# A change to a kernel

A Trainium2 kernel in raw Bass. Each change is traced through the code before it is run; then its result is given, and at the end why.

## The inputs

From the reference program:

~~~python
D_MODEL = 1024
BATCH = 1
SEQ = 512
DEPTH = 1
HEAD_DIM = 64
D_MIX = D_MODEL
RG_WIDTH = 3 * D_MIX // 8
HG_WIDTH = 3 * D_MIX // 8
SC_WIDTH = D_MIX - RG_WIDTH - HG_WIDTH
RG_HEADS = RG_WIDTH // HEAD_DIM
HG_HEADS = HG_WIDTH // HEAD_DIM
RG_CONV = 4
SC_CONV = 3
FFN_CONV = 3
RG_C = 8.0
HG_CHUNK = 64
D_FF = 2816
PLE_DIM = 256
EPS = 1e-6
PROJ_SIZES = [RG_WIDTH, RG_WIDTH,
              HG_WIDTH, HG_WIDTH, HG_WIDTH, HG_WIDTH,
              SC_WIDTH, SC_WIDTH, SC_WIDTH]
N_PROJ = sum(PROJ_SIZES)
PROJ_SPLITS = [int(s) for s in np.cumsum(PROJ_SIZES)[:-1]]
CHUNK = 64
Q_BLOCK = 128
NORM_EPS = 1e-6
MLA_HEADS = 8
MLA_Q_RANK = 384
MLA_KV_RANK = 256
MLA_NOPE = 64
MLA_ROPE = 32
MLA_QK_DIM = MLA_NOPE + MLA_ROPE
MLA_V = 64
ROPE_THETA = 10000.0
FOX_HEADS = 8
FOX_HEAD_DIM = 64
FOX_WIDTH = FOX_HEADS * FOX_HEAD_DIM
SSM_HEADS = 16
SSM_HEAD_DIM = 64
SSM_INNER = SSM_HEADS * SSM_HEAD_DIM
SSM_GROUPS = 2
SSM_STATE = 128
SSM_CONV = 4
N_BRANCH = 3
def setup_inputs(seed=0):
    out = dict(first_inputs(seed))
    for name, value in second_inputs(seed + 1).items():
        if name != "x":
            out[name + "_2"] = value
    return out
def setup_inputs(seed=0):
    import zlib
    import numpy as np
    out = dict(_drawn_inputs(seed))
    spreads = {}
    factors = {'rg_b_r': 8.0,
     'rg_b_i': 8.0,
     'mix_out_gain': 3.052,
     'norm_ffn_gain': 3.954,
     'norm_mix_g_2': 3.354,
     'b_gate_2': 8.0,
     'mla_q_norm_g_2': 8.0,
     'mla_kv_norm_g_2': 8.0,
     'mla_q_gain_2': 8.0,
     'mla_k_gain_2': 8.0,
     'fox_q_gain_2': 8.0,
     'fox_k_gain_2': 8.0,
     'ssm_conv_b_2': 22.966,
     'ssm_D_2': 200.0,
     'ssm_norm_g_2': 18.958,
     'norm_ffn_g_2': 12.221,
     'ffn_conv_b_2': 23.913}
    for name, (base, spread) in spreads.items():
        noise = np.random.default_rng([zlib.crc32(name.encode()), seed]).standard_normal(out[name].shape)
        drawn = base * np.exp(spread * noise) if base else spread * noise
        out[name] = __import__('jax').numpy.asarray(drawn.astype(out[name].dtype))
    for name, factor in factors.items():
        out[name] = (out[name] * factor).astype(out[name].dtype)
    return out
~~~

## The kernel

This version passes the check below. Parts that the changes do not touch are left out, as marked.

~~~python
from contextlib import ExitStack
import numpy as np
import concourse.bass as bass
from concourse import mybir
F32 = mybir.dt.float32
F32R = mybir.dt.float32r
I32 = mybir.dt.int32
ACT = mybir.ActivationFunctionType
ALU = mybir.AluOpType
AX = mybir.AxisListType.X
P = 128
S = 512
NT = S // P
D = 1024
KD = D // P
# ... lines 16 to 19 left out
RG, HG, SC = 3, 3, 2
A_U, A_GATE, B_Q, B_F, B_V, B_G, C_B, C_C, C_V = 0, 3, 6, 9, 12, 15, 18, 20, 22
N_PROJ = 24
# ... lines 23 to 47 left out
PARAM_ROWS = [
# ... lines 49 to 58 left out
    for tile, name, rows, first in PARAM_ROWS:
# ... lines 60 to 62 left out
PCOL, PUSED = param_columns()
def pc(name, first=0):
    return PCOL[name, first]
# ... lines 66 to 85 left out
LEVELS = 7
# ... lines 87 to 111 left out
X_IN, X_WOUT1, X_DOWN1, X_PLE, X_WOUT2, X_DOWN2 = 0, 8, 16, 24, 32, 40
# ... lines 113 to 118 left out
def build(nc, dram, out):
    ctx = ExitStack()
    with ctx:
# ... lines 122 to 130 left out
        X = fixed("X", [P, KD, S])
# ... lines 132 to 134 left out
        HHI = fixed("HHI", [P, KD, S], F32R)
        HLO = fixed("HLO", [P, KD, S], F32R)
        IDENT = fixed("IDENT", [P, P])
# ... lines 138 to 145 left out
        PRM = fixed("PRM", [P, 5 * P])
        EPSC = fixed("EPSC", [P, 1])
        CNEG = fixed("CNEG", [P, 2, RG])
        LOWB = fixed("LOWB", [P, 2, HG])
        SOFT = fixed("SOFT", [P, 4, RG])
# ... lines 151 to 160 left out
        NRM = at("NRM", 0, [P, KD, S])
        PROWS = at("PROWS", 16, [P, 5, P])
        XTOK = at("XTOK", 20, [P, NT, D])
        Z = at("Z", 0, [P, N_PROJ, S])
        YP = at("YP", 48, [P, KD, S])
        HMASK = at("HMASK", 64, [P, LEVELS + 1, P], I32)
        WR = at("WR", 68, [P, RG, P])
        WI = at("WI", 69.5, [P, RG, P])
        RR = at("RR", 71, [P, RG, S])
        IG = at("IG", 77, [P, RG, S])
        TH = at("TH", 83, [P, RG, S])
        AD = at("AD", 89, [P, RG, S])
        MSCR = at("MSCR", 71, [P, 10, P])
        MSCRI = at("MSCRI", 77, [P, 2, P], I32)
# ... lines 175 to 197 left out
        OTOK = at("OTOK", 16, [P, NT, D])
# ... lines 199 to 275 left out
        PS = ctx.enter_context(nc.psum_tensor("PS", [P, 8, S], F32))
# ... lines 277 to 279 left out
        n_sq, n_ms, n_r, n_h, n_hi, n_lo = (sem(f"n_{x}") for x in "sq ms r h hi lo".split())
        s_x, n_sum = sem("s_x"), sem("n_sum")
        s_const, s_mask, s_zeroed, s_params, s_pt, s_ptc, s_setup_a, s_setup_v = (
            sem(x) for x in "s_const s_mask s_zeroed s_params s_pt s_ptc s_setup_a s_setup_v".split())
        s_xin, s_xt, s_small = sem("s_xin"), sem("s_xt"), sem("s_small")
# ... lines 285 to 296 left out
        def rows(w):
            return w.rearrange("o (k p) n -> p (o k) n", p=P)
        block = ctx.enter_context(nc.Block())
        @block.sync
        def _(sp):
            def load(t, slot, kts, cols, src):
                if not isinstance(t, int) or t >= 2:
                    sp.wait_ge(s_lo, t - 1)
                half = kts // 2
                for k in (slice(0, half), slice(half, kts)):
                    sp.dma_start(wtile(WRAW, slot, kts, cols)[:, k, :], src[:, k, :]).then_inc(s_raw[slot], 16)
            def columns(name, w, at=0, skip=0):
                t0 = TILE0[name]
                with sp.Fori(skip // 2, TILES[name] // 2) as i:
                    for j in range(2):
                        col = sp.snap(i * 512 + (at + j * 256))
                        load(i * 2 + (t0 + j), (t0 + j) % 2, KD, 256, w[:, :, bass.ds(col, 256)])
            def ffn(n):
                up, down = rows(dram["ffn_w_up" + SUFFIX[n]]), rows(dram["ffn_w_down" + SUFFIX[n]])
                t0 = TILE0[f"up{n}"]
                with sp.Fori(0, NF // 2) as i:
                    for j in range(2):
                        col = sp.snap(i * 256 + j * DFF)
                        load(i * 2 + (t0 + j), (t0 + j) % 2, KD, 256, up[:, :, bass.ds(col, 256)])
                t0 = TILE0[f"down{n}"]
                with sp.Fori(0, 2) as i:
                    for half in range(2):
                        for part, (k0, kts) in enumerate(DOWN_PARTS):
# ... lines 325 to 330 stand in the diff
                if name in ("rg_b_r", "rg_b_i"):
                    form, sizes = "o (c a) d -> (o c) (a d)", {"a": 2}
# ... lines 333 to 344 stand in the diff
                                 dram[name].rearrange("o (c a) d e -> a d (o c) e", a=2)[h]).then_inc(s_small, 16)
            sp.wait_ge(s_signs, 1)
            one_column = "o d -> d o"
            for to, name in ((SMB[32:40, 0:1], "fox_b_f_2"), (SMB[64:80, 0:1], "ssm_dt_bias_2"), (SMB[64:80, 2:3], "ssm_A_log_2"),
                             (QKG[0:64, 0:1], "fox_q_gain_2"), (QKG[64:128, 0:1], "fox_q_gain_2"),
                             (QKG[0:64, 1:2], "fox_k_gain_2"), (QKG[64:128, 1:2], "fox_k_gain_2"),
                             (QKG[0:QK, 2:3], "mla_q_gain_2"), (QKG[0:QK, 3:4], "mla_k_gain_2")):
                sp.dma_start(to, dram[name].rearrange(one_column)).then_inc(s_small, 16)
            for h in range(2):
                with nc.allow_non_contiguous_dma("16 words in all"):
                    sp.dma_start(DSKIP[h * HD:(h + 1) * HD, :],
                                 dram["ssm_D_2"].rearrange("o (c h) -> h o c", h=2)[h].broadcast_to([HD, KD])
                                 ).then_inc(s_small, 16)
            sp.dma_start(INVF[NOPE:QK, :], dram["inv_freq"]).then_inc(s_small, 16)
            columns("proj1", w_in, skip=2)
            columns("wout1", rows(dram["w_out"]))
            ffn(1)
            for q in range(NT):
                sp.dma_start(PTOK[:, q, :], dram["p"][0, 0, q * P:(q + 1) * P, :]).then_inc(e_p, 16)
            t = TILE0["pleproj"]
            load(t, t % 2, 2, D, rows(dram["ple_w_proj"]))
            columns("plegate", rows(dram["ple_w_gate"]))
            w_in2 = rows(dram["w_in_2"])
            t = TILE0["small"]
            sp.wait_ge(s_lo, t - 1)
            small = wtile(WRAW, t % 2, KD, SMALL_W)
            sp.dma_start(small[:, :, ROPE:64], w_in2[:, :, COL_F:COL_F + 32]).then_inc(s_fcols, 16)
            sp.wait_ge(s_fcols, 16)
            sp.dma_start(small[:, :, 0:ROPE], w_in2[:, :, COL_KROPE:COL_KROPE + ROPE]).then_inc(s_raw[t % 2], 16)
            sp.dma_start(small[:, :, 64:80], w_in2[:, :, COL_DT:COL_DT + 16]).then_inc(s_raw[t % 2], 16)
# ... lines 375 to 379 left out
            for j, width in enumerate((256, 256, 128)):
                load(t + j, (t + j) % 2, KD, width, w_in2[:, :, j * 256:j * 256 + width])
            uq, ukv = rows(dram["mla_w_uq_2"]), rows(dram["mla_w_ukv_2"])
            t0 = TILE0["mlahead"]
            with sp.Fori(0, 2) as i:
                for j in range(2):
                    t, slot = i * 2 + (t0 + j), (t0 + j) % 2
                    q_col, kv_col = sp.snap(i * 384 + j * 192), sp.snap(i * 512 + j * 256)
                    t_free = sp.snap(t - 1)
                    sp.wait_ge(s_lo, t_free)
                    sp.dma_start(wtile(WRAW, slot, 3, 192), uq[:, :, bass.ds(q_col, 192)]).then_inc(s_raw[slot], 16)
                    sp.dma_start(wtile(WRAW, slot, 2, 256, offset=576), ukv[:, :, bass.ds(kv_col, 256)]
                                 ).then_inc(s_raw[slot], 16)
            br_mla, br_fox, br_ssm = (rows(dram[f"w_br_{n}_2"]) for n in ("mla", "fox", "ssm"))
            t0 = TILE0["merge"]
            with sp.Fori(1, 3) as i:
                for pair in range(2):
                    col = sp.snap(i * 512 + (pair * 256 - 512))
                    for j, b in ((0, 0), (1, 1), (2, None), (3, 2), (4, None)):
                        n = t0 + 5 * pair + j
                        t, slot = i * 10 + (n - 10), n % 2
                        if b is not None:
                            gate_col = sp.snap(i * 512 + (COL_GATE + b * D + pair * 256 - 512))
                            load(t, slot, KD, 256, w_in2[:, :, bass.ds(gate_col, 256)])
                        elif j == 4:
                            load(t, slot, KD, 256, br_ssm[:, :, bass.ds(col, 256)])
                        else:
                            sp.wait_ge(s_lo, t - 1)
                            for k, w in enumerate((br_mla, br_fox)):
                                sp.dma_start(wtile(WRAW, slot, 4, 256, offset=k * 1024), w[:, :, bass.ds(col, 256)]
                                             ).then_inc(s_raw[slot], 16)
            columns("wout2", rows(dram["w_out_2"]))
            ffn(2)
            for q in range(NT):
                sp.wait_ge(s_oc, q + 1)
                sp.wait_ge(s_oa, q + 1)
                sp.dma_start(out[0, q * P:(q + 1) * P, :], OTOK[:, q, :]).then_inc(s_out, 16)
            sp.wait_ge(s_out, 16 * NT)
        @block.gpsimd
        def _(pool):
            def select(t, pattern, fill, op=ALU.is_ge, cm=1, base=0):
# ... lines 421 to 424 left out
            pool.drain().then_inc(s_zeroed, 1)
# ... lines 426 to 430 left out
            for t, v in ((IDENT, 0.0), (ONES, 1.0), (BONES, 0.0), (TRI, 1.0), (CAUSAL, 0.0), (CHUNKED, 0.0),
                         (RESET, 1.0), (EPSC, EPS)):
                pool.memset(t[:], v)
            pool.iota(MSCRI[:, 0, :], pattern=[[1, P]], base=0, channel_multiplier=0)
            pool.iota(MSCRI[:, 1, :], pattern=[[0, P]], base=0, channel_multiplier=1)
            pool.drain()
            select(IDENT[:], [[-1, P]], 1.0, op=ALU.not_equal)
# ... lines 438 to 445 left out
            pool.drain().then_inc(s_const, 1)
            pool.wait_ge(s_mask, 1)
            select(MSCR[:, 9, :], [[1, P]], 4096.0, cm=-1).then_inc(s_mask, 1)
            def sum_squares(name, first):
                pool.wait_ge(n_h, NORM_BASE[name])
                pool.wait_ge(s_x, first + 1)
                pool.tensor_tensor(R[:], X[:, 0, :], X[:, 0, :], ALU.mult)
                with pool.Fori(0, KD - 1) as i:
                    xc = X[:, bass.ds(i + 1, 1), :]
                    pool.wait_ge(s_x, i + (first + 2))
                    pool.tensor_tensor(LNT[:].unsqueeze(1), xc, xc, ALU.mult)
                    pool.drain()
                    pool.tensor_tensor(R[:], R[:], LNT[:], ALU.add)
# ... lines 459 to 463 left out
            pool.dma_start(POSI[NOPE:QK, :], dram["positions_2"].broadcast_to([ROPE, S])).then_inc(s_pos, 16)
# ... lines 465 to 478 left out
            pool.wait_ge(n_lo, LO_BEFORE["ssm"] + KD)
# ... lines 480 to 511 left out
        def _(act):
# ... lines 513 to 521 left out
            def norm(name, src, ready, scratch, width, to=None):
                use, first, n = NORM_USE[name], NORM_BASE[name], NORM_N[name]
                if first:
                    act.wait_ge(n_h, first)
                    act.wait_ge(n_lo, LO_BEFORE[name])
                act.preload_act_table_set(LOG_EXP)
                for c in range(0 if name in STREAMED else n):
                    act.wait_ge(*ready(c))
                    act.activation(scratch[:, c, :], src(c), ACT.Square).then_inc(n_sq, 1)
                act.wait_ge(n_ms, use + 1)
                act.activation(LNT[:], PS[:, 4, :], ACT.Ln, bias=EPSC[:, 0:1], scale=1.0 / width)
                act.drain()
                act.activation(R[:], LNT[:], ACT.Exp, scale=-0.5).then_inc(n_r, 1)
                if to is not None:
                    for c in range(n):
                        act.wait_ge(n_h, first + c + 1)
                        act.activation(to[:, c, :], scratch[:, c, :], ACT.Copy).then_inc(n_hi, 1)
            def evacuate(name, to, func=ACT.Copy, part=None):
                t0, c0 = TILE0[name], CHUNK0[name]
                with act.Fori(*(part or (0, TILES[name] // 2))) as i:
                    for j in range(2):
                        hi_in_loop(i, 2, t0 + j + 1)
                        for m in range(2):
                            c = 2 * j + m
                            bank = (c0 + c) % 4
                            act.wait_ge(s_chunk, i * 4 + (c0 + c + 1))
                            act.activation(to[:, bass.ds(i * 4 + c, 1), :], PS[:, bank:bank + 1, :], func
                                           ).then_inc(s_bank_free, 1)
# ... lines 550 to 553 left out
            def ffn(n):
                t0, c0, tap, first = TILE0[f"up{n}"], CHUNK0[f"up{n}"], FFN_TAP[n][2], (n - 1) * NF
                bias = pc("ffn_conv_b_2")
                with act.Fori(0, NF // 2) as i:
                    def newest(c, acc, chunk):
                        act.wait_ge(s_chunk, i * 4 + (c0 + c + 1))
                        act.activation(acc, PS[:, (c0 + c) % 4, :], ACT.Identity,
                                       bias=PRM[:, bass.ds(chunk + bias, 1)] if n == 2 else 0.0,
                                       scale=PRM[:, bass.ds(chunk + tap, 1)]).then_inc(f_acc, 1)
# ... lines 563 to 565 left out
                    hi_in_loop(i, 2, t0 + 2)
                    for m in range(2):
                        act.wait_ge(f_tap, i * 4 + (2 * first + m + 1))
                        act.activation(FG[:, m, :], FG[:, m, :], ACT.Silu).then_inc(f_silu, 1)
                    for m in range(2):
                        newest(2 + m, FU[:, m, :], i * 2 + (NF + m))
                    for m in range(2):
                        act.wait_ge(f_prod, i * 2 + (first + m + 1))
                        act.activation(FHI[:, bass.ds(i * 2 + m, 1), :], FU[:, m:m + 1, :], ACT.Copy).then_inc(f_hi, 1)
                    act.wait_ge(f_lo, i * 2 + (first + 2))
                t0 = TILE0[f"down{n}"]
                if n == 1:
                    split_ahead("down1", 6)
                else:
                    for t in range(t0 + 1, t0 + TILES["down2"]):
# ... lines 581 to 595 stand in the diff
                                      bias=PRM[:, pc("rg_b_r") + c:pc("rg_b_r") + c + 1])
            last.then_inc(rg_act, 1)
            evacuate("proj1", Z, part=(3, 4))
            act.wait_ge(rg_pe, RG_PE["i_gate"])
            for c in range(RG):
                last = act.activation(IG[:, c, :], PS[:, 4 + c, :], ACT.Sigmoid,
                                      bias=PRM[:, pc("rg_b_i") + c:pc("rg_b_i") + c + 1])
            last.then_inc(rg_act, 1)
            act.drain()
            for c in range(RG):
                act.activation(TH[:, c, :], RR[:, c, :], ACT.Tanh, scale=CNEG[:, 0, c:c + 1])
                act.activation(AD[:, c, :], RR[:, c, :], ACT.Exp, scale=CNEG[:, 0, c:c + 1])
                last = act.activation(Z[:, A_U + c, :], RR[:, c, :], ACT.Exp, scale=CNEG[:, 1, c:c + 1])
            last.then_inc(rg_act, 1)
            evacuate("proj1", Z, part=(4, 5))
            act.wait_ge(rg_dve, RG_DVE["b2"])
            act.activation(TH[:], TH[:], ACT.Sqrt, scale=-1.0).then_inc(rg_act, 1)
            act.activation(Z[:, A_GATE:A_GATE + RG, :], Z[:, A_GATE:A_GATE + RG, :], ACT.Gelu_apprx_tanh
                           ).then_inc(rg_act, 1)
            evacuate("proj1", Z, part=(5, 6))
            act.wait_ge(rg_dve, RG_DVE["gated"])
            with act.Fori(0, HG) as i:
# ... lines 618 to 621 left out
                act.activation(HG_[:], Z[:, bass.ds(i + B_F, 1), :], ACT.Sigmoid)
                act.activation(HQ[:], Z[:, bass.ds(i + B_Q, 1), :], ACT.Silu)
                act.activation(HVS[:], Z[:, bass.ds(i + B_V, 1), :], ACT.Copy).then_inc(hg_act, 1)
# ... lines 625 to 627 left out
                for b in range(LEVELS):
# ... lines 629 to 639 left out
                act.activation(YP[:, bass.ds(i + RG, 1), :], PS[:, 3:4, :], ACT.Copy).then_inc(hg_act, 1)
            act.activation(Z[:, B_G:B_G + HG, :], Z[:, B_G:B_G + HG, :], ACT.Silu).then_inc(hn_g, 1)
# ... lines 642 to 651 left out
            for c in range(KD):
                act.wait_ge(hn_y, c + 1)
                act.activation(HHI[:, c, :], YP[:, c, :], ACT.Copy).then_inc(hn_hi, 1)
            split_ahead("wout1", 2)
            norm("ffn1", lambda c: X[:, c, :], lambda c: (s_x, X_WOUT1 + c + 1), NRM, D, HHI)
            ffn(1)
            for c in range(KD):
                act.wait_ge(s_x, X_DOWN1 + c + 1)
                act.activation(HHI[:, c, :], X[:, c, :], ACT.Copy).then_inc(e_hi, 1)
# ... lines 661 to 669 left out
            for c in range(KD):
# ... lines 671 to 673 left out
                if c >= 2:
                    act.wait_ge(s_x, X_PLE + c - 1)
                act.activation(PG[:, c % 2, :], PS[:, (c0 + c) % 4, :], ACT.Sigmoid).then_inc(s_bank_free, 1)
                act.drain().then_inc(e_g, 1)
            norm("final", lambda c: X[:, c, :], lambda c: (s_x, X_PLE + c + 1), NRM, D)
            norm("mix2", lambda c: X[:, c, :], lambda c: (n_h, NORM_BASE["mix2"]), NRM, D, HHI)
# ... lines 680 to 692 left out
            w, b = pc("ssm_conv_w_2") + 3 * NXBC, pc("ssm_conv_b_2")
            with act.Fori(0, 3) as i:
                for j in range(2):
                    hi_in_loop(i, 2, t0 + j + 1)
                    for m in range(2):
# ... lines 698 to 700 left out
                        act.activation(XBC[:, bass.ds(i * 4 + c, 1), :], PS[:, bank:bank + 1, :], ACT.Identity,
                                       bias=PRM[:, bass.ds(i * 4 + (b + c), 1)], scale=PRM[:, bass.ds(i * 4 + (w + c), 1)]
# ... lines 703 to 728 left out
            norm("ssm", lambda c: XBC[:, c, :], lambda c: (ss_dve, SS_DVE["y1"]), NS, SSM, YSHI)
# ... lines 730 to 794 left out
            norm("mlaq", lambda c: CR[:, c, :], lambda c: (s_chunk, c0 + 5), NC, MLA_Q, CQHI)
            norm("mlakv", lambda c: CR[:, 3 + c, :], lambda c: (s_chunk, c0 + 5), NC, MLA_KV, CQHI[:, 3:5, :])
            act.wait_ge(n_lo, LO_BEFORE["ffn2"])
# ... lines 798 to 835 left out
            t0, c0, gate = TILE0["merge"], CHUNK0["merge"], pc("b_gate_2")
            with act.Fori(0, 2) as i:
                for pair in range(2):
                    t, c, chunk = t0 + 5 * pair, c0 + 12 * pair, 2 * pair
                    act.wait_ge(g_lo, i * 4 + (chunk + 1))
                    def sigmoids(branch, to, first):
                        for m in range(2):
                            n = c + first + m
                            act.wait_ge(s_chunk, i * 24 + (n + 1))
                            act.activation(to[:, m, :], PS[:, n % 4, :], ACT.Sigmoid,
                                           bias=PRM[:, bass.ds(i * 4 + (gate + branch * KD + chunk + m), 1)]
# ... lines 847 to 862 left out
            norm("ffn2", lambda c: X[:, c, :], lambda c: (s_x, X_WOUT2 + c + 1), NRM, D, HHI)
# ... lines 864 to 868 left out
        def _(dve):
            def lo(t, slot):
                dve.wait_ge(s_hi, t + 1)
                dve.tensor_tensor(WLO[:, slot, :], WRAW[:, slot, :], f32(WHI[:, slot, :]), ALU.subtract
                                  ).then_inc(s_lo, 1)
            def add_lo(to, a, hi_part):
                return dve.tensor_tensor(to, a, f32(hi_part), ALU.subtract)
            def stt(out, in0, scalar, in1, op0=ALU.mult, op1=ALU.mult):
                return dve.scalar_tensor_tensor(out=out, in0=in0, scalar=scalar, in1=in1, op0=op0, op1=op1)
            def norm(name, src, gain, scratch, hi_to=None, lo_to=None, out=None):
                use, n = NORM_USE[name], NORM_N[name]
                dve.wait_ge(n_r, use + 1)
                def low(c):
                    dve.wait_ge(n_hi, LO_BEFORE[name] + c + 1)
                    add_lo(lo_to[:, c, :], scratch[:, c, :], hi_to[:, c, :]).then_inc(n_lo, 1)
                for c in range(n):
                    to = scratch[:, c, :] if out is None else out(c)
                    stt(to, src(c), PRM[:, gain + c:gain + c + 1], R[:]).then_inc(n_h, 1)
                    if lo_to is not None and c:
                        low(c - 1)
                if lo_to is not None:
                    low(n - 1)
            def lo_only(name, per, part=None):
                t0 = TILE0[name]
                with dve.Fori(*(part or (0, TILES[name] // per))) as i:
                    for j in range(per):
                        lo(i * per + (t0 + j + 1), (t0 + j + 1) % 2)
            def add_to_residual(name, loops, per, ends, last=False):
                t0, c0 = TILE0[name], CHUNK0[name]
                def body(i, offset=0, skip_last=False):
                    done = 0
                    for j in range(per):
                        if not (skip_last and j == per - 1):
                            lo(i * per + (t0 + j + 1), (t0 + j + 1) % 2)
                        if j in ends:
                            for _ in range(2):
                                bank = (c0 + done) % 4
                                xc = X[:, bass.ds(i * 4 + done, 1), :]
                                dve.wait_ge(s_chunk, i * 4 + (c0 + done + 1))
                                dve.tensor_tensor(xc, xc, PS[:, bank:bank + 1, :], ALU.add).then_inc(s_bank_free, 1)
                                dve.drain().then_inc(s_x, 1)
# ... lines 910 to 914 left out
            def ffn(n):
                t0, c0, first = TILE0[f"up{n}"], CHUNK0[f"up{n}"], (n - 1) * NF
                with dve.Fori(0, NF // 2) as i:
                    def taps(c, acc, chunk):
                        bank = (c0 + c) % 4
                        dve.wait_ge(f_acc, i * 4 + (2 * first + c + 1))
                        stt(acc[:, 1:], PS[:, bank, 0:S - 1], PRM[:, bass.ds(chunk + FFN_TAP[n][1], 1)], acc[:, 1:],
                            op1=ALU.add)
                        dve.drain()
                        stt(acc[:, 2:], PS[:, bank, 0:S - 2], PRM[:, bass.ds(chunk + FFN_TAP[n][0], 1)], acc[:, 2:],
                            op1=ALU.add).then_inc(s_bank_free, 1)
# ... lines 926 to 939 left out
            def log1p_of(e, s2, p, rd):
                dve.tensor_scalar(rd, e, 2.0, None, ALU.add)
                dve.drain()
                dve.reciprocal(rd, rd)
                dve.drain()
                dve.tensor_tensor(e, e, rd, ALU.mult)
                dve.drain()
                dve.tensor_tensor(s2, e, e, ALU.mult)
                dve.drain()
                dve.tensor_scalar(p, s2, 1.0 / 17, None, ALU.mult)
                dve.drain()
                for k in (15, 13, 11, 9, 7, 5, 3):
                    stt(p, p, 1.0 / k, s2, op0=ALU.add)
                    dve.drain()
                stt(p, p, 1.0, e, op0=ALU.add)
# ... lines 955 to 999 stand in the diff
            U = YP[:, 0:RG, :]
            w = pc("rg_conv_w")
            for c in range(RG):
                dve.tensor_scalar(U[:, c, :], Z[:, A_U + c, :], PRM[:, w + 3 * RG + c:w + 3 * RG + c + 1],
                                  PRM[:, pc("rg_conv_b") + c:pc("rg_conv_b") + c + 1], ALU.mult, ALU.add)
            for back in (1, 2, 3):
                dve.drain()
                k = w + (3 - back) * RG
# ... lines 1008 to 1018 stand in the diff
            dve.tensor_tensor(IG[:], IG[:], TH[:], ALU.mult)
            dve.drain()
            for c in range(RG):
                dve.tensor_tensor_scan(U[:, c, :], AD[:, c, :], IG[:, c, :], 0.0, ALU.mult, ALU.add)
            dve.drain().then_inc(rg_dve, 1)
            dve.wait_ge(s_bank_free, 4 + CHUNK0["wout1"])
            cv, acc = Z[:, C_C:C_C + SC, :], Z[:, C_V:C_V + SC, :]
            dve.tensor_tensor(cv, cv, acc, ALU.mult)
            dve.drain()
            w = pc("sc_conv_w")
            for c in range(SC):
                dve.tensor_scalar(acc[:, c, :], cv[:, c, :], PRM[:, w + 2 * SC + c:w + 2 * SC + c + 1], None, ALU.mult)
            for back in (1, 2):
                dve.drain()
                k = w + (2 - back) * SC
                for c in range(SC):
                    stt(acc[:, c, back:], cv[:, c, 0:S - back], PRM[:, k + c:k + c + 1], acc[:, c, back:], op1=ALU.add)
            dve.drain()
            dve.tensor_tensor(YP[:, RG + HG:KD, :], acc, Z[:, C_B:C_B + SC, :], ALU.mult)
            dve.drain().then_inc(sc_done, 1)
            dve.wait_ge(rg_act, RG_ACT["gelus"])
            dve.tensor_tensor(U, U, Z[:, A_GATE:A_GATE + RG, :], ALU.mult)
            dve.memset(HS[:], 0.0)
            dve.drain().then_inc(rg_dve, 1)
            with dve.Fori(0, HG) as i:
# ... lines 1044 to 1050 left out
                def level_exponents(b):
# ... lines 1052 to 1054 left out
                    dve.tensor_tensor(d_even, mid, even, ALU.subtract)
                    dve.tensor_tensor(d_odd, odd, mid, ALU.subtract)
# ... lines 1057 to 1066 left out
                def take(level):
                    for h in range(2):
                        dve.copy_predicated(
                            out=HST[:, h, :].rearrange("p (q n) -> p q n", n=P),
                            mask=HMASK[:, level, :].unsqueeze(1).broadcast_to([P, NT, P]),
# ... lines 1072 to 1076 left out
                dve.tensor_scalar(HG_[:], HG_[:], LOWB[:, 1, bass.ds(i, 1)], LOWB[:, 0, bass.ds(i, 1)], ALU.mult, ALU.add)
                dve.drain()
                dve.tensor_scalar(HK[:], HG_[:], -1.0, 1.0, ALU.mult, ALU.add)
                dve.drain().then_inc(hg_dve, 1)
                act("logf")
                dve.tensor_tensor_scan(HG_[:], RESET[:], HG_[:], 0.0, ALU.mult, ALU.add)
                dve.drain()
                for b in range(LEVELS + 1):
                    if b < LEVELS:
# ... lines 1086 to 1090 left out
                pe(f"g{LEVELS - 1}")
                gv = HG_[:].rearrange("p (q n) -> p q n", n=P)
                dve.tensor_tensor(HKD[:].rearrange("p (q n) -> p q n", n=P), gv[:, :, P - 1:P].broadcast_to([P, NT, P]), gv,
                                  ALU.subtract)
                dve.drain().then_inc(hg_dve, 1)
                take(LEVELS - 1)
                act("decays")
                pe(f"g{LEVELS}")
# ... lines 1099 to 1101 left out
                take(LEVELS)
                pe("states")
                for q in range(3):
                    for h in range(2):
# ... lines 1106 to 1109 left out
                        else:
                            stt(HS[b, q, b], HS[b, q - 1, b], HEGL[b, q:q + 1], new, op1=ALU.add)
                    dve.drain()
                dve.drain().then_inc(hg_dve, 1)
            for c in range(KD):
                dve.wait_ge(hn_r, c // 4 + 1)
                g = pc("mix_out_gain") + c
                stt(YP[:, c, :], YP[:, c, :], PRM[:, g:g + 1], SQ1[:, c, :])
                if RG <= c < RG + HG:
                    dve.wait_ge(hn_g, 1)
                    dve.drain()
                    dve.tensor_tensor(YP[:, c, :], YP[:, c, :], Z[:, B_G + c - RG, :], ALU.mult)
                dve.drain().then_inc(hn_y, 1)
                if c:
                    dve.wait_ge(hn_hi, c)
                    add_lo(HLO[:, c - 1, :], YP[:, c - 1, :], HHI[:, c - 1, :])
            dve.wait_ge(hn_hi, KD)
            add_lo(HLO[:, KD - 1, :], YP[:, KD - 1, :], HHI[:, KD - 1, :]).then_inc(hn_lo, 1)
            add_to_residual("wout1", 2, 2, (0, 1))
            norm("ffn1", lambda c: X[:, c, :], pc("norm_ffn_gain"), NRM, HHI, HLO)
            ffn(1)
            for c in range(KD):
                dve.wait_ge(e_hi, c + 1)
                add_lo(HLO[:, c, :], X[:, c, :], HHI[:, c, :]).then_inc(e_lo, 1)
# ... lines 1134 to 1138 left out
            for c in range(KD):
# ... lines 1140 to 1145 left out
                dve.tensor_tensor(X[:, c, :], X[:, c, :], PG[:, c % 2, :], ALU.add)
                dve.drain().then_inc(s_x, 1)
            norm("final", lambda c: X[:, c, :], pc("final_norm_gain"), NRM, out=lambda c: X[:, c, :])
            norm("mix2", lambda c: X[:, c, :], pc("norm_mix_g_2"), NRM, HHI, HLO)
# ... lines 1150 to 1156 left out
            dve.tensor_scalar(SMT[small, 0, :], SMC[small, :], SMB[small, 0:1], SMB[small, 1:2], ALU.add, ALU.mult)
            dve.drain().then_inc(ss_dve, 1)
            t0, c0, w = TILE0["xbc"], CHUNK0["xbc"], pc("ssm_conv_w_2")
            with dve.Fori(0, 3) as i:
                for j in range(2):
                    lo(i * 2 + (t0 + j + 1), (t0 + j + 1) % 2)
                    for m in range(2):
                        c = 2 * j + m
                        dve.wait_ge(x_acc, i * 4 + (c + 1))
                        for back in (1, 2, 3):
                            acc = XBC[:, bass.ds(i * 4 + c, 1), back:]
                            bank = (c0 + c) % 4
                            last = stt(acc, PS[:, bank:bank + 1, 0:S - back],
                                       PRM[:, bass.ds(i * 4 + (w + (3 - back) * NXBC + c), 1)], acc, op1=ALU.add)
# ... lines 1171 to 1176 left out
            log1p_of(SMT[small, 1, :], SMT[small, 2, :], SMT[small, 3, :], SMT[small, 4, :])
            lo(t0 + 2, (t0 + 2) % 2)
            stt(SMT[small, 0, :], SMT[small, 0, :], 0.0, SMT[small, 3, :], ALU.max, ALU.add)
# ... lines 1180 to 1184 left out
            dve.tensor_tensor_scan(CUM[32:64, :], ONES[32:64, 0:1].broadcast_to([32, S]), SMT[32:64, 2, :], 0.0, ALU.mult, ALU.add)
            dve.tensor_tensor_scan(CUM[decay_rows, :], RESET[decay_rows, :], SMT[decay_rows, 2, :], 0.0, ALU.mult, ALU.add)
# ... lines 1187 to 1190 left out
            dve.tensor_tensor(SMT[decay_rows, 3, :].rearrange("p (q n) -> p q n", n=P),
                              by_tile[:, :, P - 1:P].broadcast_to([16, NT, P]), by_tile, ALU.subtract)
# ... lines 1193 to 1267 left out
            def output(u, at, col):
                dve.wait_ge(a_pv, at(u + 1))
                dve.reciprocal(NMX[:, 2, u:u + 1], NMX[:, 1, u:u + 1])
# ... lines 1271 to 1309 left out
            norm("mlaq", lambda c: CR[:, c, :], pc("mla_q_norm_g_2"), NC, CQHI, CQLO)
            norm("mlakv", lambda c: CR[:, 3 + c, :], pc("mla_kv_norm_g_2"), NC, CQHI[:, 3:5, :], CQLO[:, 3:5, :])
            half, rope = ROPE // 2, slice(NOPE, QK)
            for n in range(2):
                dve.tensor_scalar(SW[rope, n, 0:half], IDENT[rope, NOPE + half:QK], -1.0, QKG[rope, 2 + n:3 + n], ALU.mult, ALU.mult)
                dve.tensor_scalar(SW[rope, n, half:ROPE], IDENT[rope, NOPE:NOPE + half], QKG[rope, 2 + n:3 + n], None, ALU.mult)
# ... lines 1316 to 1324 left out
            dve.tensor_scalar(n, n, ROUNDING, None, ALU.add)
            dve.drain()
            dve.tensor_scalar(n, n, ROUNDING, None, ALU.subtract)
            dve.drain()
            for part in TWO_PI_PARTS:
                stt(ang, n, -part, ang, op1=ALU.add)
# ... lines 1331 to 1333 left out
            stt(cos, t, np.pi / 2, ang, ALU.add, ALU.add)
# ... lines 1335 to 1345 left out
            dve.tensor_tensor(KROT[rope, :], KROT[rope, :], MR[rope, :], ALU.add)
# ... lines 1347 to 1349 left out
            with dve.Fori(0, 2) as i:
                for j in range(2):
                    lo(i * 2 + (t0 + j + 1), (t0 + j + 1) % 2)
                    for hh in range(2):
# ... lines 1354 to 1361 left out
                        dve.tensor_tensor(QR[rope, hh, :], QR[rope, hh, :], MR[rope, :], ALU.add)
# ... lines 1363 to 1370 left out
            with dve.Fori(0, 2) as i:
                for pair in range(2):
                    t, c, chunk = t0 + 5 * pair, c0 + 12 * pair, 2 * pair
                    def gated(gate, to, first):
# ... lines 1375 to 1380 left out
                        if first != 4:
                            dve.tensor_tensor(GA[:], GA[:], GB[:], ALU.add)
# ... lines 1383 to 1395 left out
            norm("ffn2", lambda c: X[:, c, :], pc("norm_ffn_g_2"), NRM, HHI, HLO)
# ... lines 1397 to 1401 left out
        def _(pe):
            def mm(out, lhsT, rhs, start=True, stop=True):
                return pe.matmul(out, lhsT, rhs, start=start, stop=stop)
            def exact(out, w_hi, w_lo, r_hi, r_lo, kts, start=True, stop=True, opening=False, ready=None):
                for k in range(kts):
                    if ready is not None:
                        pe.wait_ge(n_lo, ready + k + 1)
# ... lines 1409 to 1419 left out
            def columns(name, rhs, norm=None, part=None):
                ready = None if norm is None else LO_BEFORE[norm]
                t0, c0 = TILE0[name], CHUNK0[name]
                with pe.Fori(*(part or (0, TILES[name] // 2))) as i:
# ... lines 1424 to 1430 left out
            def down(name):
                t0, c0 = TILE0[name], CHUNK0[name]
                with pe.Fori(0, 2) as i:
                    for half in range(2):
                        for part, (k0, kts) in enumerate(DOWN_PARTS):
                            j = 3 * half + part
                            pe.wait_ge(s_lo, i * 6 + (t0 + j + 1))
                            for m in range(2):
                                c = 2 * half + m
                                if part == 0:
                                    pe.wait_ge(s_bank_free, i * 4 + (c0 + c + 1))
                                last = exact(PS[:, (c0 + c) % 4, :], *weights((t0 + j) % 2, kts, 256, m * P),
                                             *moving(FHI, FLO, k0), kts, start=part == 0, stop=part == 2,
                                             opening=m == 0)
                                if part == 2:
                                    last.then_inc(s_chunk, 1)
            def norm(name, scratch):
                use, first, n = NORM_USE[name], SQ_BASE[name], NORM_N[name]
                if use:
                    pe.wait_ge(n_r, use)
                if name in STREAMED:
                    pe.wait_ge(n_sum, STREAMED.index(name) + 1)
                    last = mm(PS[:, 4, :], ONES[:], R[:])
                else:
                    for c in range(n):
                        pe.wait_ge(n_sq, first + c + 1)
# ... lines 1457 to 1468 stand in the diff
                    pe.wait_ge(s_x, c - 3)
# ... lines 1470 to 1475 stand in the diff
            pe.wait_ge(rg_dve, RG_DVE["u"])
            for c in range(RG):
                last = mm(PS[:, 4 + c, :], WR[:, c, :], YP[:, c, :])
            last.then_inc(rg_pe, 1)
            columns("proj1", (HHI, HLO), part=(3, 4))
            pe.wait_ge(rg_act, RG_ACT["r_sigmoid"])
            for c in range(RG):
                last = mm(PS[:, 4 + c, :], WI[:, c, :], YP[:, c, :])
            last.then_inc(rg_pe, 1)
            columns("proj1", (HHI, HLO), part=(4, 6))
            pe.wait_ge(rg_act, RG_ACT["sigmoids"])
            pe.wait_ge(s_bank_free, 4 + CHUNK0["wout1"])
            with pe.Fori(0, HG) as i:
                def act(name):
                    pe.wait_ge(hg_act, i * len(HG_ACT) + HG_ACT[name])
                def dve(name):
                    pe.wait_ge(hg_dve, i * len(HG_DVE) + HG_DVE[name])
                for level in range(LEVELS + 1):
# ... lines 1494 to 1504 left out
                for q in range(NT):
                    cols = slice(q * P, (q + 1) * P)
                    pe.transpose(PS[:, 0, cols], HVS[:, cols], IDENT[:])
                    last = pe.transpose(PS[:, 1, cols], HKD[:, cols], IDENT[:])
# ... lines 1509 to 1530 left out
            columns("wout1", (HHI, HLO))
            norm("ffn1", NRM)
            columns("up1", (HHI, HLO), "ffn1")
# ... lines 1534 to 1536 left out
            for k in range(PLE // P):
                for q in range(NT):
                    last = pe.transpose(PS[:, 6 + k, q * P:(q + 1) * P], PTOK[:, q, k * P:(k + 1) * P], IDENT[:])
# ... lines 1540 to 1543 left out
            for c in range(KD):
                pe.wait_ge(s_bank_free, c0 + c + 1)
                exact(PS[:, (c0 + c) % 4, :], *weights(t0 % 2, 2, D, c * P), *moving(PHI, PLO), 2,
                      opening=c == 0).then_inc(s_chunk, 1)
            pe.wait_ge(e_lo, KD)
            columns("plegate", (HHI, HLO))
            norm("final", NRM)
            norm("mix2", NRM)
# ... lines 1552 to 1554 left out
            exact(PS[0:SMALL_W, c % 4, :], *weights(t % 2, KD, SMALL_W, 0, width=SMALL_W), *moving(HHI, HLO), KD,
                  opening=True, ready=LO_BEFORE["mix2"]).then_inc(s_chunk, 1)
            columns("xbc", (HHI, HLO))
            columns("z", (HHI, HLO))
# ... lines 1559 to 1561 left out
            for q in range(NT):
                cols = slice(q * P, (q + 1) * P)
                last = pe.transpose(PS[:, 0, cols], PACK[:, cols], IDENT[:])
            last.then_inc(ss_pe, 1)
            pe.wait_ge(ss_act, SS_ACT["silu"])
            for g in range(2):
                if g:
                    pe.wait_ge(ss_dve, SS_DVE["y0"])
                for q in range(NT):
                    cols = slice(q * P, (q + 1) * P)
                    for j in range(4):
                        pe.transpose(PS[:, 4 + q, j * P:(j + 1) * P], XBC[:, 4 * g + j, cols], IDENT[:])
                    pe.transpose(PS[:, 1, cols], XBC[:, 8 + g, cols], IDENT[:])
# ... lines 1575 to 1594 left out
                for q in range(NT):
                    for j in range(4):
                        last = pe.transpose(PS[:, 4 + j, q * P:(q + 1) * P], YT[:, q, j * P:(j + 1) * P], IDENT[:])
                last.then_inc(ss_pe, 1)
            norm("ssm", NS)
            def attention(k_rows, slot, at, values):
# ... lines 1601 to 1616 left out
                for u in range(8):
# ... lines 1618 to 1620 left out
                    for kb in range(u % 4 + 1):
                        last = pe.transpose(PS[:, 4 + u % 2, kb * P:(kb + 1) * P], PR[:, u % 2, kb * P:(kb + 1) * P], IDENT[:])
# ... lines 1623 to 1629 left out
            def heads_out():
                for c in range(4):
                    for q in range(NT):
                        last = pe.transpose(PS[:, 4 + c, q * P:(q + 1) * P], OH[:, q, c * P:(c + 1) * P], IDENT[:])
                    last.then_inc(o_t, 1)
            t0, c0 = TILE0["foxqk"], CHUNK0["foxqk"]
            with pe.Fori(0, 2) as i:
# ... lines 1637 to 1641 left out
                for j in range(2):
                    pe.wait_ge(s_lo, i * 2 + (t0 + j + 1))
                    for m in range(2):
                        c = 2 * j + m
                        pe.wait_ge(s_bank_free, i * 4 + (c0 + c + 1))
                        exact(PS[:, (c0 + c) % 4, :], *weights((t0 + j) % 2, KD, 256, m * P), *moving(HHI, HLO), KD,
# ... lines 1648 to 1652 left out
            for half in range(2):
# ... lines 1654 to 1656 left out
                for tc in range(NT):
                    c, cols = c0 + 4 * half + tc, slice(tc * P, (tc + 1) * P)
                    pe.wait_ge(s_bank_free, c + 1)
                    exact(PS[:, c % 4, 0:256], lambda k: HHI[:, k, cols], lambda k: HLO[:, k, cols], w_hi, w_lo, KD,
# ... lines 1661 to 1687 left out
            pe.wait_ge(n_lo, LO_BEFORE["ffn2"])
# ... lines 1689 to 1753 left out
            pe.wait_ge(s_x, X_DOWN2 + KD)
# ... lines 1755 to 1759 left out
def kernel(**inputs):
# ... lines 1761 to 1765 left out
    dram = {name: nc.dram_tensor(name, a.shape, mybir.dt.from_np(a.dtype), kind="ExternalInput").ap()
# ... lines 1767 to 1771 left out
~~~

## The check

Each version is built for the chip and then run in the instruction-level simulator with its race detector on. The run must end, and the outputs must be finite and agree with the reference within bounds. A version can fail by a data race, a semaphore race, a deadlock, NaN or inf, wrong values, a read of memory that it has not written, or a refusal by the build. The simulator fills memory that was never written with NaN and refuses most reads of bytes that still belong to an earlier tile.

## Change 1, to the kernel above

~~~diff
--- before.py
+++ after.py
@@ -325,6 +325,12 @@
                             j = 3 * half + part
                             col = sp.snap(i * 512 + half * 256)
                             load(i * 6 + (t0 + j), (t0 + j) % 2, kts, 256, down[:, k0:k0 + kts, bass.ds(col, 256)])
+            for q in range(NT):
+                sp.dma_start(XTOK[:, q, :], dram["x"][0, q * P:(q + 1) * P, :]).then_inc(s_xin, 16)
+            w_in = rows(dram["w_in"])
+            sp.wait_ge(s_zeroed, 1)
+            for t in range(2):
+                load(t, t, KD, 256, w_in[:, :, t * 256:(t + 1) * 256])
             for tile, name, n, first in PARAM_ROWS:
                 a = dram[name]
                 form, sizes = {1: "(r p) -> r p", 2: "o (c p) -> (o c) p", 3: "o k (c p) -> (o k c) p"}[len(a.shape)], {"p": P}
@@ -333,12 +339,6 @@
                 row = pc(name, first) - tile * P
                 sp.dma_start(PROWS[row:row + n, tile, :], a.rearrange(form, **sizes)[first:first + n, :]
                              ).then_inc(s_params, 16)
-            for q in range(NT):
-                sp.dma_start(XTOK[:, q, :], dram["x"][0, q * P:(q + 1) * P, :]).then_inc(s_xin, 16)
-            w_in = rows(dram["w_in"])
-            sp.wait_ge(s_zeroed, 1)
-            for t in range(2):
-                load(t, t, KD, 256, w_in[:, :, t * 256:(t + 1) * 256])
             for h in range(2):
                 for to, name in ((WR, "rg_w_r"), (WI, "rg_w_i")):
                     sp.dma_start(to[h * HD:(h + 1) * HD, :, h * HD:(h + 1) * HD],
@@ -581,15 +581,15 @@
                         hi_at(t)
             act.wait_ge(s_const, 1)
             hi_at(0)
-            act.wait_ge(s_ptc, 5)
+            norm("mix1", lambda c: X[:, c, :], lambda c: (s_x, X_IN + c + 1), NRM, D, HHI)
+            act.wait_ge(n_lo, KD)
+            evacuate("proj1", Z, part=(0, 2))
             act.activation(SOFT[:, 0, :], PRM[:, pc("rg_lambda"):pc("rg_lambda") + RG], ACT.Abs)
             act.drain()
             act.activation(SOFT[:, 0, :], SOFT[:, 0, :], ACT.Exp, scale=-1.0).then_inc(s_setup_a, 1)
             act.wait_ge(s_setup_v, 1)
             act.activation(LOWB[:, 0, :], LOWB[:, 1, :], ACT.Exp).then_inc(s_setup_a, 1)
-            norm("mix1", lambda c: X[:, c, :], lambda c: (s_x, X_IN + c + 1), NRM, D, HHI)
-            act.wait_ge(n_lo, KD)
-            evacuate("proj1", Z, part=(0, 3))
+            evacuate("proj1", Z, part=(2, 3))
             act.wait_ge(rg_pe, RG_PE["r_gate"])
             for c in range(RG):
                 last = act.activation(RR[:, c, :], PS[:, 4 + c, :], ACT.Sigmoid,
@@ -955,45 +955,14 @@
                 dve.drain()
                 dve.tensor_scalar(p, p, 2.0, None, ALU.mult)
                 dve.drain()
+            for c in range(KD):
+                dve.wait_ge(s_xt, c + 1)
+                dve.tensor_copy(X[:, c, :], PS[:, c % 4, :]).then_inc(s_x, 1)
             for tile in range(5):
                 dve.wait_ge(s_pt, tile + 1)
                 dve.tensor_copy(PRM[:, tile * P:tile * P + PUSED[tile]], PS[:, 5 + tile % 2, 0:PUSED[tile]]
                                 ).then_inc(s_ptc, 1)
-            for c in range(KD):
-                dve.wait_ge(s_xt, c + 1)
-                dve.tensor_copy(X[:, c, :], PS[:, c % 4, :]).then_inc(s_x, 1)
-            lam = PRM[:, pc("rg_lambda"):pc("rg_lambda") + RG]
-            dve.wait_ge(s_setup_a, 1)
-            log1p_of(SOFT[:, 0, :], SOFT[:, 1, :], SOFT[:, 2, :], SOFT[:, 3, :])
-            dve.tensor_scalar(SOFT[:, 0, :], lam, -1.0, 0.0, ALU.mult, ALU.max)
-            dve.drain()
-            dve.tensor_tensor(SOFT[:, 0, :], SOFT[:, 0, :], SOFT[:, 2, :], ALU.add)
-            dve.drain()
-            dve.tensor_scalar(CNEG[:, 0, :], SOFT[:, 0, :], -8.0, None, ALU.mult)
-            dve.tensor_scalar(CNEG[:, 1, :], SOFT[:, 0, :], -16.0, None, ALU.mult)
-            low = PRM[:, pc("hg_lower_bounds"):pc("hg_lower_bounds") + HG]
-            dve.tensor_tensor(LOWB[:, 1, :], low, low, ALU.subtract)
-            dve.drain().then_inc(s_setup_v, 1)
-            dve.wait_ge(s_setup_a, 2)
-            dve.reciprocal(SOFT[:, 1, :], LOWB[:, 0, :])
-            dve.drain()
-            dve.tensor_tensor(SOFT[:, 1, :], SOFT[:, 1, :], LOWB[:, 0, :], ALU.mult)
-            dve.drain()
-            dve.tensor_tensor(LOWB[:, 0, :], SOFT[:, 1, :], SOFT[:, 1, :], ALU.subtract)
-            dve.drain()
-            dve.tensor_scalar(LOWB[:, 1, :], LOWB[:, 0, :], -1.0, 1.0, ALU.mult, ALU.add)
             lo(0, 0)
-            dve.wait_ge(s_const, 1)
-            dve.tensor_tensor(MSCRI[:, 0, :], MSCRI[:, 0, :], MSCRI[:, 1, :], ALU.bitwise_xor)
-            dve.drain()
-            dve.tensor_copy(MSCR[:, 9, :], MSCRI[:, 0, :]).then_inc(s_mask, 1)
-            dve.wait_ge(s_mask, 2)
-            for b in range(LEVELS + 1):
-                dve.tensor_scalar(MSCR[:, b, :], MSCR[:, 9, :], float(2 ** b), None, ALU.is_ge)
-            dve.tensor_scalar(HMASK[:, 0, :], MSCR[:, 9, :], 0.0, None, ALU.is_equal)
-            dve.drain()
-            for b in range(LEVELS):
-                dve.tensor_tensor(HMASK[:, 1 + b, :], MSCR[:, b, :], MSCR[:, b + 1, :], ALU.subtract)
             norm("mix1", lambda c: X[:, c, :], pc("norm_mix_gain"), NRM, HHI, HLO)
             lo_only("proj1", 2, (0, 2))
             dve.wait_ge(s_bank_free, 4 + CHUNK0["proj1"] + 2 * RG)
@@ -1008,11 +977,42 @@
                 for c in range(RG):
                     stt(U[:, c, back:], Z[:, A_U + c, 0:S - back], PRM[:, k + c:k + c + 1], U[:, c, back:], op1=ALU.add)
             dve.drain().then_inc(rg_dve, 1)
+            lam = PRM[:, pc("rg_lambda"):pc("rg_lambda") + RG]
+            dve.wait_ge(s_setup_a, 1)
+            log1p_of(SOFT[:, 0, :], SOFT[:, 1, :], SOFT[:, 2, :], SOFT[:, 3, :])
+            dve.tensor_scalar(SOFT[:, 0, :], lam, -1.0, 0.0, ALU.mult, ALU.max)
+            dve.drain()
+            dve.tensor_tensor(SOFT[:, 0, :], SOFT[:, 0, :], SOFT[:, 2, :], ALU.add)
+            dve.drain()
+            dve.tensor_scalar(CNEG[:, 0, :], SOFT[:, 0, :], -8.0, None, ALU.mult)
+            dve.tensor_scalar(CNEG[:, 1, :], SOFT[:, 0, :], -16.0, None, ALU.mult)
+            low = PRM[:, pc("hg_lower_bounds"):pc("hg_lower_bounds") + HG]
+            dve.tensor_tensor(LOWB[:, 1, :], low, low, ALU.subtract)
+            dve.drain().then_inc(s_setup_v, 1)
+            dve.wait_ge(s_setup_a, 2)
+            dve.reciprocal(SOFT[:, 1, :], LOWB[:, 0, :])
+            dve.drain()
+            dve.tensor_tensor(SOFT[:, 1, :], SOFT[:, 1, :], LOWB[:, 0, :], ALU.mult)
+            dve.drain()
+            dve.tensor_tensor(LOWB[:, 0, :], SOFT[:, 1, :], SOFT[:, 1, :], ALU.subtract)
+            dve.drain()
+            dve.tensor_scalar(LOWB[:, 1, :], LOWB[:, 0, :], -1.0, 1.0, ALU.mult, ALU.add)
             lo_only("proj1", 2, (2, 5))
             dve.wait_ge(rg_act, RG_ACT["exps"])
             stt(TH[:], Z[:, A_U:A_U + RG, :], 1.0, TH[:], op0=ALU.add)
             dve.drain().then_inc(rg_dve, 1)
             lo_only("proj1", 2, (5, 6))
+            dve.wait_ge(s_const, 1)
+            dve.tensor_tensor(MSCRI[:, 0, :], MSCRI[:, 0, :], MSCRI[:, 1, :], ALU.bitwise_xor)
+            dve.drain()
+            dve.tensor_copy(MSCR[:, 9, :], MSCRI[:, 0, :]).then_inc(s_mask, 1)
+            dve.wait_ge(s_mask, 2)
+            for b in range(LEVELS + 1):
+                dve.tensor_scalar(MSCR[:, b, :], MSCR[:, 9, :], float(2 ** b), None, ALU.is_ge)
+            dve.tensor_scalar(HMASK[:, 0, :], MSCR[:, 9, :], 0.0, None, ALU.is_equal)
+            dve.drain()
+            for b in range(LEVELS):
+                dve.tensor_tensor(HMASK[:, 1 + b, :], MSCR[:, b, :], MSCR[:, b + 1, :], ALU.subtract)
             dve.tensor_tensor(IG[:], IG[:], U, ALU.mult)
             dve.drain()
             dve.wait_ge(rg_act, RG_ACT["beta"])
@@ -1457,12 +1457,6 @@
                         last = mm(PS[:, 4, :], ONES[:], scratch[:, c, :], start=c == 0, stop=c == n - 1)
                 last.then_inc(n_ms, 1)
             pe.wait_ge(s_const, 1)
-            pe.wait_ge(s_params, 16 * len(PARAM_ROWS))
-            for tile in range(5):
-                if tile >= 2:
-                    pe.wait_ge(s_ptc, tile - 1)
-                n = PUSED[tile]
-                pe.transpose(PS[:, 5 + tile % 2, 0:n], PROWS[0:n, tile, :], IDENT[0:n, 0:n]).then_inc(s_pt, 1)
             pe.wait_ge(s_xin, 16 * NT)
             for c in range(KD):
                 if c >= 4:
@@ -1470,6 +1464,12 @@
                 for q in range(NT):
                     last = pe.transpose(PS[:, c % 4, q * P:(q + 1) * P], XTOK[:, q, c * P:(c + 1) * P], IDENT[:])
                 last.then_inc(s_xt, 1)
+            pe.wait_ge(s_params, 16 * len(PARAM_ROWS))
+            for tile in range(5):
+                if tile >= 2:
+                    pe.wait_ge(s_ptc, tile - 1)
+                n = PUSED[tile]
+                pe.transpose(PS[:, 5 + tile % 2, 0:n], PROWS[0:n, tile, :], IDENT[0:n, 0:n]).then_inc(s_pt, 1)
             norm("mix1", NRM)
             columns("proj1", (HHI, HLO), "mix1", (0, 3))
             pe.wait_ge(s_small, SMALL_LOADS)
~~~

### Trace

1. Hunks in order.
   - SP: `XTOK` loads (`s_xin`), the `s_zeroed` wait and weight loads 0 and 1 (`s_raw`) move ahead of the `PROWS` loads (`s_params`).
   - ACT: `wait_ge(s_ptc, 5)` goes. `SOFT`/`LOWB` exponentials (`s_setup_a`, `s_setup_v`) move between proj1 parts (0, 2) and (2, 3).
   - DVE: `X` copies precede `PRM` copies. `CNEG`/`LOWB` setup moves after the U convolution. The mask block (`MSCRI`, `MSCR`, `HMASK`, `s_const`, `s_mask`) moves after `lo_only("proj1", 2, (5, 6))`.
   - PE: x transposes (banks 0-3) precede parameter transposes (banks 5, 6).

2. Can the SP order block anything? Loads 0 and 1 skip the `s_lo` wait, since `t >= 2` is false. `s_zeroed` comes from a Pool drain placed before the iotas. `XTOK` occupies 20 to 36 KiB and `PROWS` 16 to 18.5, so they are disjoint. This closes.

3. Do PE and DVE still meet? PE x chunk 4 waits `s_x` 1, chunk 7 waits 4. DVE gives one per `s_xt`. Then PE parameter tile 2 waits `s_ptc` 1 and tile 4 waits 3, while DVE copies tile by tile. Both sides moved alike, so there is no cycle. Banks 5 and 6 are next written by `mm(PS[:, 4 + c, :]...)`, after `RG_DVE["u"]`, which follows the DVE copies.

4. Is `PRM` ordered for ACT without `s_ptc`? ACT waits `n_lo` KD before reading `rg_lambda`. DVE posts that from instructions after the copies, and the Trainium skill's tensor engine page calls the DVE queue strict FIFO. In `norm("mix1")` DVE itself reads the gain with `lo(0, 0)` between. PE waits for `s_ptc` 3 before posting `n_ms`, so tiles 0 to 2 are ordered through `n_r`. Tiles 3 and 4 would have no such chain. The gain's tile stands in left-out lines, so a possible exposure stays open there.

5. Is the setup handshake live? ACT evacuates chunks 0 to 7 in (0, 2). DVE's `lo_only` (0, 2) makes tiles 1 to 4, enough for those chunks. DVE finishes U and waits `s_setup_a` 1. ACT posts it, waits `s_setup_v` 1, and DVE posts that. ACT then posts 2 and goes on to (2, 3), and DVE to (2, 5). `CNEG` is complete well before the exponentials that use it, because the later `rg_dve`-free path still passes `s_setup_v` after both `CNEG` writes. Closed.

6. Who owns the mask scratch at its new time? `MSCRI` is at 77 KiB, 2 x 128 x 4 bytes = 1 KiB, so 77 to 78. `IG` is at 77, 3 x 512 x 4 = 6 KiB, so 77 to 83. `MSCR` is 5 KiB from 71 to 76, inside `RR` (71 to 77). `HMASK` is 64 to 68, just above `YP` (48 to 64).

7. The iotas fill `MSCRI` early. ACT waits `s_const` 1 at its start, then runs `act.activation(IG[:, c, :], PS[:, 4 + c, :], ACT.Sigmoid, ...)`. For c = 0 it covers 77 to 79 KiB, thus all of `MSCRI`. DVE waits `RG_ACT["exps"]` before the moved block, and that increment follows the IG sigmoids on ACT. So order is established by semaphores: iota, sigmoid, XOR. No race arises here.

8. What does the XOR read? It reads sigmoid bit patterns from `IG[:, 0, 0:128]` and `IG[:, 0, 128:256]`, instead of column and partition numbers, and writes the result over `IG[:, 0, 0:128]`. Next comes `dve.tensor_tensor(IG[:], IG[:], U, ALU.mult)`, which uses those corrupted gates and feeds the scan into `U` for chunk 0.

9. Could this be NaN? Sigmoids lie in 0 to 1, with sign and top exponent bit zero. Their XOR keeps both zero, hence is finite. The masks are also wrong: `MSCR[:, 9, :]` holds integer values of mostly millions. Every threshold 1 to 128 is then passed, the differences are 0, and `HMASK` selects almost nothing for the gated linear heads. Excluded pairs existed before as well (fill 4096), so empty masks only drop terms.

10. Is `RR` damaged while live? Its readers are the TH, AD and Z activations, all before `exps`. `MSCR` writes come afterward, and Pool's select waits `s_mask` 1. That reuse closes.

11. Pool now holds at `wait_ge(s_mask, 1)` until late. If `mix1` were in `STREAMED`, its `n_sum` would come from Pool after this wait: a deadlock. The list is left out. `pool.wait_ge(n_h, NORM_BASE[name])` is unconditional, which suits later norms; nothing printed puts mix1 there.

12. Weighing: the `MSCRI`/`IG` overlap is certain on every schedule, fully ordered and finite, corrupting both the recurrence input and the masks. The step 4 exposure and the Pool hold are only possible. The forecast is finite outputs that disagree with the reference.

Verdict before the run: it gives wrong values (chance of passing: 3 in 100).

### Result

The version read memory that it had not written, or went out of bounds.

~~~text
RuntimeError: Attempt to read data for sbuf tensor MSCRI_86 (id: 43) accessed memory that's potentially conflicting with
  - IG_82 (line 160, 
~~~

## Trying a fix

Steps 6 to 8 found this: the refused `MSCRI` read is the moved `bitwise_xor`, after the sigmoid took those bytes for `IG` (message cut there). The mask block must finish before `RG_DVE["u"]` releases ACT. Step 4's unordered `PRM` tiles get a drain.

~~~diff
--- before.py
+++ after.py
@@ -963,7 +963,19 @@
                 dve.tensor_copy(PRM[:, tile * P:tile * P + PUSED[tile]], PS[:, 5 + tile % 2, 0:PUSED[tile]]
                                 ).then_inc(s_ptc, 1)
+            dve.drain()
             lo(0, 0)
             norm("mix1", lambda c: X[:, c, :], pc("norm_mix_gain"), NRM, HHI, HLO)
             lo_only("proj1", 2, (0, 2))
+            dve.wait_ge(s_const, 1)
+            dve.tensor_tensor(MSCRI[:, 0, :], MSCRI[:, 0, :], MSCRI[:, 1, :], ALU.bitwise_xor)
+            dve.drain()
+            dve.tensor_copy(MSCR[:, 9, :], MSCRI[:, 0, :]).then_inc(s_mask, 1)
+            dve.wait_ge(s_mask, 2)
+            for b in range(LEVELS + 1):
+                dve.tensor_scalar(MSCR[:, b, :], MSCR[:, 9, :], float(2 ** b), None, ALU.is_ge)
+            dve.tensor_scalar(HMASK[:, 0, :], MSCR[:, 9, :], 0.0, None, ALU.is_equal)
+            dve.drain()
+            for b in range(LEVELS):
+                dve.tensor_tensor(HMASK[:, 1 + b, :], MSCR[:, b, :], MSCR[:, b + 1, :], ALU.subtract)
             dve.wait_ge(s_bank_free, 4 + CHUNK0["proj1"] + 2 * RG)
             U = YP[:, 0:RG, :]
@@ -1003,15 +1015,4 @@
             dve.drain().then_inc(rg_dve, 1)
             lo_only("proj1", 2, (5, 6))
-            dve.wait_ge(s_const, 1)
-            dve.tensor_tensor(MSCRI[:, 0, :], MSCRI[:, 0, :], MSCRI[:, 1, :], ALU.bitwise_xor)
-            dve.drain()
-            dve.tensor_copy(MSCR[:, 9, :], MSCRI[:, 0, :]).then_inc(s_mask, 1)
-            dve.wait_ge(s_mask, 2)
-            for b in range(LEVELS + 1):
-                dve.tensor_scalar(MSCR[:, b, :], MSCR[:, 9, :], float(2 ** b), None, ALU.is_ge)
-            dve.tensor_scalar(HMASK[:, 0, :], MSCR[:, 9, :], 0.0, None, ALU.is_equal)
-            dve.drain()
-            for b in range(LEVELS):
-                dve.tensor_tensor(HMASK[:, 1 + b, :], MSCR[:, b, :], MSCR[:, b + 1, :], ALU.subtract)
             dve.tensor_tensor(IG[:], IG[:], U, ALU.mult)
             dve.drain()
~~~

The masks are now built after `norm("mix1")` but before the drain that posts `RG_DVE["u"]`. PE's r gate and ACT's `RR` and `IG` writes follow that post, so 71 to 79 KiB is still scratch. Pool needs only `s_mask` 1 to answer. The failed run got DVE past `mix1` while Pool was held, so no deadlock is expected there. The `PRM` drain adds no wait on another engine. A left-out scratch tile remains a small risk. Chance of passing: 88 in 100.

The patched version passed the check.

The pass confirms that the mask block is in time there, with `mix1` still ahead of it; the patched version was not run on a chip. It cures the fault and gives up only the mask block's latest position. "The mask block must finish before `RG_DVE["u"]`" is too strong: between U's increment and the `s_setup_v` post would do, since ACT waits there before `RR` and `IG`. No run tested the `PRM` drain alone, so its need is unproven.

## Why change 1 failed

The deciding rule is the check's: most reads of bytes that have passed to another tensor are refused, as this one was. The code supplies the overlap and the order.

In the original kernel the block stood before `norm("mix1")`, whose `n_lo` ACT awaited, so no gate sigmoid could reach the scratch before its last read.

A chip would be harmed too, by the code: the XOR would take sigmoid bits, spoil the masks and overwrite part of `IG` (not run).

The trace in hindsight. Steps 6 to 8 found the overlap and order correctly. Step 12 went wrong: "corrupting both the recurrence input and the masks", "finite outputs that disagree with the reference". It assumed the simulator would carry out the stale read. The check as stated refuses "most reads of bytes that still belong to an earlier tile", and it refused this one, so the run stops before any value is compared. Step 9's numbers describe only what might follow without the checker, and are not run.

Step 4 left tiles 3 and 4 of `PRM` open. The `lo(0, 0)` subtraction already stood between the last copy and the gain reads, and the Trainium skill's VectorE page reports that one intervening instruction removed the measured staleness. The patched version adds a drain in front of it, which makes the order explicit. The refusal does not show that this exposure was a fault.

Step 11's Pool hold in front of `mix1` also remains in the patched version, where the block still follows `norm("mix1")`. It ran to the end, so that feared deadlock did not occur.

To carry over. When setup code moves later, compare the byte ranges of its scratch with tensors placed by hand at the same offsets, and find the wait that keeps their first writer behind the last scratch read. If that writer is instead ordered ahead of the read and the bytes still belong to it, as here, forecast for most reads the refused read before wrong values; if nothing orders the two, forecast a race.
